# A change to a kernel

A Trainium2 kernel in raw Bass. Each change is traced through the code before it is run; then its result is given, and at the end why.

## The inputs

From the reference program:

~~~python
D_MODEL = 1024
BATCH = 1
SEQ = 256
DEPTH = 2
HEAD_DIM = 64
H_MLA = 8
H_MOBA = 8
MLA_WIDTH = H_MLA * HEAD_DIM
MOBA_WIDTH = H_MOBA * HEAD_DIM
D_MIX = MLA_WIDTH + MOBA_WIDTH
Q_LORA = 256
KV_LORA = 128
NOPE_DIM = 64
ROPE_DIM = 32
V_DIM = HEAD_DIM
QK_DIM = NOPE_DIM + ROPE_DIM
ROPE_THETA = 10000.0
MOBA_BLOCK = 256
MOBA_TOPK = 3
Q_BLOCK = 128
MOBA_Q_CHUNK = 64
N_BUCKETS = 32
REL_MAX_DIST = 4096
EPS = 1e-6
IN_SPLITS = (Q_LORA, KV_LORA, ROPE_DIM, MLA_WIDTH, MOBA_WIDTH, MOBA_WIDTH, MOBA_WIDTH, MOBA_WIDTH)
IN_OFFSETS = (Q_LORA,
              Q_LORA + KV_LORA,
              Q_LORA + KV_LORA + ROPE_DIM,
              Q_LORA + KV_LORA + ROPE_DIM + MLA_WIDTH,
              Q_LORA + KV_LORA + ROPE_DIM + MLA_WIDTH + MOBA_WIDTH,
              Q_LORA + KV_LORA + ROPE_DIM + MLA_WIDTH + 2 * MOBA_WIDTH,
              Q_LORA + KV_LORA + ROPE_DIM + MLA_WIDTH + 3 * MOBA_WIDTH)
GRID_W = 64
BLOCK = 128
NA_HEADS = 8
NA_ROW_K = 8
NA_COL_K = 16
def setup_inputs(seed=0):
    out = dict(first_inputs(seed))
    for name, value in second_inputs(seed + 1).items():
        if name != "x":
            out[name + "_2"] = value
    return out
def setup_inputs(seed=0):
    import zlib
    import numpy as np
    out = dict(_drawn_inputs(seed))
    spreads = {}
    factors = {'norm_g': 4.2,
     'b_ada': 2.977,
     'mla_q_norm_g': 8.0,
     'mla_kv_norm_g': 3.878,
     'mla_q_g': 8.0,
     'mla_k_g': 8.0,
     'moba_q_g': 8.0,
     'moba_k_g': 8.0,
     'sw_sink_2': 21.624,
     'ffn2_post_g_2': 9.765,
     'ffn1_pre_g_2': 6.285,
     'ffn1_post_g_2': 8.0,
     'mix_pre_g_2': 2.815,
     'diff_lambda_k1_2': 7.085,
     'diff_subln_g_2': 4.478,
     'b_gate_2': 5.745,
     'mix_post_g_2': 4.425}
    for name, (base, spread) in spreads.items():
        noise = np.random.default_rng([zlib.crc32(name.encode()), seed]).standard_normal(out[name].shape)
        drawn = base * np.exp(spread * noise) if base else spread * noise
        out[name] = __import__('jax').numpy.asarray(drawn.astype(out[name].dtype))
    for name, factor in factors.items():
        out[name] = (out[name] * factor).astype(out[name].dtype)
    return out
~~~

## The kernel

This version passes the check below. Parts that the changes do not touch are left out, as marked.

~~~python
from collections import deque
from contextlib import ExitStack
import numpy as np
import concourse.bass as bass
from concourse import mybir
F = mybir.dt.float32
R = mybir.dt.float32r
I32 = mybir.dt.int32
ALU = mybir.AluOpType
ACT = mybir.ActivationFunctionType
AX = mybir.AxisListType.X
DM = 1024
# ... lines 13 to 16 left out
NRAW = 6
NW = 5
AHEAD = 3
STAG = 3
NSTAT = 896
C_ID, C_CAUS, C_SW, C_NA, C_COS, C_SIN, C_INV, C_ZERO, C_ONE, C_OH = (
# ... lines 23 to 59 left out
    def up(self, kind, *what):
        self.count[kind] = self.value[(kind, *what)] = self.count.get(kind, 0) + 1
        return self.sem(kind), 1
    def landed(self, kind, *what):
        self.count[kind] = self.value[(kind, *what)] = self.count.get(kind, 0) + 16
        return self.sem(kind), 16
    def at(self, kind, *what):
        return self.sem(kind), self.value[(kind, *what)] if self.known else 1
# ... lines 68 to 70 left out
    def then_inc(self, *a):
        return self
# ... lines 73 to 79 left out
    def wait_ge(self, sem, value):
        if self.seen.get(sem.name, 0) < value:
            self.seen[sem.name] = value
            self.e.wait_ge(sem, value)
class Side:
    def __init__(self):
        self.todo, self.left, self.rate, self.credit = deque(), 0, 1.0, 0.0
    def add(self, steps, n):
        self.todo.append([steps, n])
        self.left += n
    def over(self, chunks):
        self.rate, self.credit = self.left / chunks, 0.0
    def one(self):
        first = self.todo[0]
        next(first[0])
        first[1] -= 1
        self.left -= 1
        if not first[1]:
            self.todo.popleft()
    def mix(self, steps, n):
        old, m = deque(self.todo), self.left
        self.todo, self.left = deque(), 0
        def both():
            for i in range(max(n, m)):
                if i < n:
                    next(steps)
                    yield
                if i < m:
                    next(old[0][0])
                    old[0][1] -= 1
                    if not old[0][1]:
                        old.popleft()
                    yield
        self.add(both(), n + m)
    def fill(self):
        self.credit += self.rate
        while self.credit >= 1 and self.left:
            self.credit -= 1
            self.one()
        if not self.left:
            self.credit = 0.0
    def drain(self):
        while self.left:
            self.one()
# ... lines 124 to 127 left out
        self.n += 1
        return self.items[(self.n - 1) % len(self.items)]
# ... lines 130 to 143 stand in the diff
    tail = min(tail, len(chunks) - head)
    return [chunks[:head]] + [[c] for c in chunks[head:len(chunks) - tail]] + [chunks[len(chunks) - tail:]]
# ... lines 146 to 158 left out
def build(nc, d, out, ctx):
    def sb(name, shape, dt=F, where=ctx):
        return where.enter_context(nc.sbuf_tensor(name, shape, dt))
    sig = Signals(lambda name: ctx.enter_context(nc.semaphore(name)))
    up, at, landed = sig.up, sig.at, sig.landed
    banks = [ctx.enter_context(nc.psum_tensor(f"pb{i}", [128, 512], F))[:, :] for i in range(8)]
    raw = [sb(f"raw{i}", [128, 1024]) for i in range(NRAW)]
    wh = [sb(f"wh{i}", [128, 1024], R) for i in range(NW)]
    wl = [sb(f"wl{i}", [128, 1024], R) for i in range(NW)]
    xt_h, xt_l = sb("xt_h", [128, 8, 256], R), sb("xt_l", [128, 8, 256], R)
    h = sb("h", [128, 2, DM])
    cst = sb("cst", [128, C_OH])
# ... lines 171 to 175 left out
    b1 = ExitStack()
# ... lines 177 to 180 left out
    mk = sb("mk", [128, 2, 768], F, b1)
    qkv = sb("qkv", [128, 2, 1536], F, b1)
    sg = sb("sg", [128, 2, DM], F, b1)
    qt = sb("qt", [128, 8, 256], F, b1)
    kt = sb("kt", [128, 8, 256], F, b1)
    mbias = sb("mbias", [128, 8, 256], F, b1)
    ob = sb("ob", [128, 2, DM], F, b1)
    xc_h, xc_l = sb("xc_h", [128, 3, 256], R, b1), sb("xc_l", [128, 3, 256], R, b1)
# ... lines 189 to 195 stand in the diff
    krg = sb("krg", [128, 2, 64], F, b1)
    dg = sb("dg", [128, 512], F, b1)
# ... lines 198 to 204 stand in the diff
    b1.close()
    b2 = ExitStack()
    ctx.enter_context(b2)
    th2 = [sb(f"ti{i}", [128, 512], F, b2) for i in range(3)]
    ring = [sb(f"ring{i}", [128, DM], F, b2) for i in range(2)]
# ... lines 210 to 254 left out
    def stat(n, *name):
        if name not in stat_of:
            stat_of[name] = stat_of.get("next", 0)
            stat_of["next"] = stat_of[name] + n
            assert stat_of["next"] <= NSTAT, stat_of["next"]
        return st[:, stat_of[name]:stat_of[name] + n]
# ... lines 261 to 269 stand in the diff
    def moba_unit(l):
        def f(hh, t):
            nk = 128 * (t + 1)
            return {"q": qt[half(hh), hh // 2, t * 128:t * 128 + 128], "k": kt[half(hh), hh // 2, 0:nk], "nk": nk,
# ... lines 274 to 315 left out
    NU = 8
    def pe(e):
# ... lines 318 to 324 stand in the diff
            n = a.shape[0]
            return e.transpose(o, a, ident[0:n, 0:n])
        def open_bank(i, read_by):
            if i in full:
                w.wait_ge(*at(*full[i]))
            full[i] = read_by
            return banks[i]
        def rot(*read_by):
# ... lines 333 to 343 stand in the diff
            pair_no[0] += 1
            first_bank = 2 * ((pair_no[0] - 1) % 2)
            for gi, group in enumerate(groups(nk, n, head, tail)):
                taken = [take(wv[:, c0:c0 + kk, n0:n0 + n], kk, n, ("mm", g, 1) if c0 + kk == nk else None)
                         for c0, kk in group]
                for t in range(2):
                    o = banks[first_bank + t][:, 0:n]
                    for (c0, kk), (c, hi, lo) in zip(group, taken):
                        for k in range(kk):
                            kx, final = k0 + c0 + k, c0 + k == nk - 1
                            xh, xl = (v[:, kx, t * 128:t * 128 + 128] for v in x)
                            if c0 + k == 0:
                                open_bank(first_bank + t, (by, g, t))
                            w.wait_ge(*at("xh", *key(t, kx)))
                            w.wait_ge(*at("hi", c))
                            mm(o, xh, hi[:, k, :], c0 + k == 0, False)
                            w.wait_ge(*at("lo", c))
                            mm(o, xh, lo[:, k, :], False, False)
                            w.wait_ge(*at("xl", *key(t, kx)))
                            last = mm(o, xl, hi[:, k, :], False, final)
                            if final:
                                last.then_inc(*up("mm", g, t))
                            elif t == 1 and k == kk - 1:
                                last.then_inc(*up("w", c))
                    if gi == 0 and t == 0 and between:
                        between()
                if mid and gi == 1:
# ... lines 371 to 376 stand in the diff
                b = rot(by, s, c + m - 1)
                for j in range(m):
                    for t in range(2):
                        for k in ready(c + j, t):
                            w.wait_ge(*at(*k))
                        last = tr(b[:, j * 256 + t * 128:j * 256 + t * 128 + 128], src(c + j, t))
                last.then_inc(*up("tr", s, c))
        def to_xt_rows(s, src, t, ready, m):
            for c in range(0, 8, m):
# ... lines 386 to 389 left out
                for j in range(m):
                    for k in ready(c + j):
                        w.wait_ge(*at(*k))
                    last = tr(b[:, j * 128:j * 128 + 128], src(c + j))
                last.then_inc(*up("tr", s, t, c))
        def turn_heads(s, src, nblk, width, ready):
            for j in range(0, nblk, 2):
                m = min(2, nblk - j)
                b = rot("qk", s, j)
                for i in range(m):
                    for t in range(2):
                        for k in ready(t):
                            w.wait_ge(*at(*k))
                        last = tr(b[0:width, i * 256 + t * 128:i * 256 + t * 128 + 128], src(j + i, t))
                last.then_inc(*up("tr", s, j))
        def attention(name, l, ready, vready):
            line = UNITS[name, l]
            a = (name, l)
            for k in range(NU + 3):
                if 2 <= k <= NU + 1:
# ... lines 410 to 419 left out
                    for j in range(nj):
                        for c in range(nk // 128):
                            last = tr(b[:, j * 256 + c * 128:j * 256 + c * 128 + 128],
                                      p[:, j * 256 + c * 128:j * 256 + c * 128 + 128])
                    last.then_inc(*up("pt", *a, u))
                if k < NU:
# ... lines 426 to 429 left out
                    for j, u in enumerate(line[k][1]):
                        last = mm(b[:, j * 256:j * 256 + u["nk"]], u["q"], u["k"], True, True)
                    last.then_inc(*up("sc", *a, k))
                if k >= 3:
# ... lines 434 to 441 left out
                    for j in range(1 if name == "diff" else 2):
                        u = pr[j]
                        for c in range(u["nk"] // 128):
                            last = mm(banks[7][:, u["o"] * u["dv"]:u["o"] * u["dv"] + u["dv"]],
                                      pt[:, j * 256 + c * 128:j * 256 + c * 128 + 128], u["v"](c), c == 0,
                                      c == u["nk"] // 128 - 1)
                    last.then_inc(*up("pv", *a, i))
                yield
        def ada(tiles):
# ... lines 451 to 487 stand in the diff
        w.wait_ge(*at("rows"))
        tr(b[:, 0:126], rows[0:126, :]).then_inc(*up("rtr"))
        for _ in range(15):
            next(first)
        ps, pts = Ring(pb1), Ring(pt1)
        for l in range(NL):
            win = d["w_in"][l]
            to_xt(("x", l), lambda c, t: xn[:, t, c * 128:c * 128 + 128], 8, lambda c, t: [("xn", l, t)], by="xm")
            def xkey(t, kx):
# ... lines 497 to 505 stand in the diff
                w.wait_ge(*at("rel"))
                w.wait_ge(*at("oh"))
                mm(b[0:8, :], relb[:, :], mq[0:32, 0, 0:512], True, True).then_inc(*up("relmm"))
# ... lines 509 to 512 left out
            side.drain()
# ... lines 514 to 527 left out
            side.drain()
            turn_heads(("mlaq", l), lambda j, t: mq[:, t, j * 96:j * 96 + 96], 8, 96, lambda t: [("rope", "q", l, t)])
            turn_heads(("mlak", l), lambda j, t: mk[:, t, j * 96:j * 96 + 96], 8, 96, lambda t: [("kn", l, t)])
            side.add(attention("mla", l, [("qk", ("mlaq", l), 6), ("qk", ("mlak", l), 6)],
                               [("eva", ("kv1", l), 1)]), NU + 3)
            side.over(4)
# ... lines 534 to 548 stand in the diff
            key = lambda t, kx: (s, t, kx)
            turn_h(s, None, 0)
            wg, wd = d[w_gu][l], d[w_down][l]
            bkey = lambda t, kx: ((s, "hid", kx // 4), kx % 4 | 1)
# ... lines 553 to 632 left out
        for l in range(NL):
            for s, run in (("f1", ffn), ("mx", mixer), ("f2", ffn)):
                if run is ffn:
                    ffn((s, l), l, f"ffn{s[1]}_w_gu_2", f"ffn{s[1]}_w_down_2")
                else:
                    mixer((s, l), l)
# ... lines 639 to 645 stand in the diff
        temps = [Ring(th1), {}]
        def rot():
            turn_no[0] += 1
            return banks[4 + (turn_no[0] - 1) % 3]
# ... lines 650 to 662 stand in the diff
            temps[1][id(v)] = reader
# ... lines 664 to 669 left out
        def gemm(g, x, nk, n, evac, head=1, tail=1, between=None, mid=None):
            pair_no[0] += 1
            first_bank = 2 * ((pair_no[0] - 1) % 2)
            gs = groups(nk, n, head, tail)
            for gi, group in enumerate(gs):
# ... lines 675 to 681 left out
                stream.freed += len(group)
                if mid and gi == 1:
# ... lines 684 to 689 stand in the diff
                w.wait_ge(*at("mm", g, t))
                ac_(dst(t), ps, **kw(t)).then_inc(*up("eva", g, t))
# ... lines 692 to 695 left out
        def to_xt(s, nch, x, c0, scale=1.0):
            for c in range(0, nch, 2):
                b = rot()
                w.wait_ge(*at("tr", s, c))
# ... lines 700 to 714 left out
        def turn_heads(s, nblk, dst, width, old=None, scale=1.0):
# ... lines 716 to 723 left out
        def attention(name, l, sinks=False):
# ... lines 725 to 727 left out
            for k in range(NU + 3):
# ... lines 729 to 753 left out
                if name == "diff" and k >= 3 and (k - 3) % 4 == 3:
                    t = (k - 3) // 4
                    v = temp(("dfsq", l, t, 3))
                    w.wait_ge(*at("od", "diff", l, t))
                    for hh in range(4):
                        ac_(v[:, hh * 128:hh * 128 + 128], O[:, t, hh * 128:hh * 128 + 128], ACT.Square,
# ... lines 760 to 788 stand in the diff
                *landed("c" if name == "c" else "rows"))
        e.dma_start(cst[:, 128:], d["consts"][:, 128:C_OH]).then_inc(*landed("cst"))
        e.dma_start(h[:, :, :], d["x"].rearrange("b (t p) n -> p (b t) n", p=128)).then_inc(*landed("x"))
# ... lines 792 to 801 stand in the diff
        rot()
# ... lines 803 to 808 left out
        for _ in range(7):
            next(first)
        rows_norm(0, lambda t: ("x",))
        for _ in range(8):
            next(first)
        ps, pts, pt_read = Ring(pb1), Ring(pt1), {}
        for l in range(NL):
            if l:
                rows_norm(l, lambda t: ("hn", ("b1", 0), t, 512))
            for c in range(0, 8, 2):
                rot()
                for j in range(2):
# ... lines 821 to 830 stand in the diff
                squares(("zk", l, t), z0[:, t, 256:384], 128, [("eva", ("z", l), t)])
            if l == 0:
                b = rot()
                w.wait_ge(*at("relmm"))
                ac_(mk[0:8, 0, 0:512], b[0:8, :], scale=8.0).then_inc(*up("relb8"))
            gemm(("qb", l), XT, 8, 512, to(lambda t: qkv[:, t, 0:512]))
            for c in range(0, 3, 2):
                m = min(2, 3 - c)
                b = rot()
                w.wait_ge(*at("tr", ("c", l), c))
# ... lines 841 to 885 left out
            def silu(g, t, ps):
                v = temp(("evd", g, t))
                w.wait_ge(*at("mm", g, t))
                ac_(v[:, :], ps, ACT.Tanh, scale=0.5).then_inc(*up("tanh", g, t))
            gemm(("gmla", l), XT, 8, 512, silu)
            side.drain()
            turn_heads(("mlaq", l), 8, qt, 96, old=("od", "moba", l, 1))
            turn_heads(("mlak", l), 8, kt, 96, old=("od", "moba", l, 1), scale=gp[0:96, 2 * l + 1:2 * l + 2])
            side.add(attention("mla", l), NU + 3)
# ... lines 895 to 911 stand in the diff
        H = [[("hn", ("b1", 1), t, 512)] for t in range(2)]
# ... lines 913 to 922 left out
        def post(g, t, ps):
            s, n0 = g[0], g[-1]
            v = temp(("psq", s, t, n0))
            w.wait_ge(*at("mm", g, t))
# ... lines 927 to 1046 left out
        def lam_steps():
            for l in range(NL):
# ... lines 1049 to 1051 left out
                ac_(stat(2, "lam_e", l), stat(2, "lam_d", l), ACT.Exp).then_inc(*up("lame", l))
# ... lines 1053 to 1060 left out
        for t in range(2):
            w.wait_ge(*at(*H[t][0]))
            e.dma_start(out[0, t * 128:t * 128 + 128, :], h[:, t, :]).then_inc(*landed("out"))
# ... lines 1064 to 1070 stand in the diff
        temps = [Ring(th1), {}]
        def rot():
            turn_no[0] += 1
            return banks[4 + (turn_no[0] - 1) % 3]
        def ts(o, a, s1, s2, op0, op1):
            return e.tensor_scalar(o, a, s1, s2, op0) if op1 is None else e.tensor_scalar(o, a, s1, s2, op0, op1)
        def stt(o, a, s, b, op0, op1):
            return e.scalar_tensor_tensor(out=o, in0=a, scalar=s, in1=b, op0=op0, op1=op1)
        def tt(o, a, b, op):
            return e.tensor_tensor(o, a, b, op)
        def ttr(o, a, b, scale, init, op0, op1, acc):
# ... lines 1082 to 1096 stand in the diff
            temps[1][id(v)] = reader
            return v, before
# ... lines 1099 to 1103 left out
        def gemm(g, x, nk, n, evac, head=1, tail=1, between=None, mid=None):
            pair_no[0] += 1
            first_bank = 2 * ((pair_no[0] - 1) % 2)
            for gi, group in enumerate(groups(nk, n, head, tail)):
# ... lines 1108 to 1114 left out
                stream.freed += len(group)
                if mid and gi == 1:
# ... lines 1117 to 1122 stand in the diff
        def old_read(x):
            if id(x[0]) in last_read:
                w.wait_ge(*at(*last_read[id(x[0])]))
        def to_xt(s, nch, x, c0, scale=1.0):
            for c in range(0, nch, 2):
# ... lines 1128 to 1130 left out
                stt(x[1][:, c0 + c:c0 + c + 2, :], b.rearrange("p (c n) -> p c n", n=256), scale,
                    x[0][:, c0 + c:c0 + c + 2, :].bitcast(F), ALU.mult, ALU.subtract).then_inc(*up("xl", s, c + 1))
# ... lines 1133 to 1153 left out
        def sum_squares(name, nh, hd, src_n):
            v, _ = turn_of_temp(("ss", *name))
# ... lines 1156 to 1212 left out
        def by_sums(dst, key):
            def f(t, ps, sums):
# ... lines 1215 to 1217 left out
                e.reciprocal(rec, sums).then_inc(*up("rec", *key, t))
                w.wait_ge(*at("rec", *key, t))
# ... lines 1220 to 1236 stand in the diff
            w.wait_ge(*at("cols"))
            tt(mod[:, l, j * 4:j * 4 + 4], b[:, 0:4], cols[:, at_:at_ + 4], ALU.add).then_inc(*up("mod", l, j))
        b = rot()
        w.wait_ge(*at("ctr"))
        e.tensor_copy(cols[:, 0:8], b[:, 0:8]).then_inc(*up("ccol"))
        w.wait_ge(*at("ctanh"))
# ... lines 1243 to 1251 stand in the diff
                ts(stat(1, "rv", l, t), stat(1, "rn", l, t), 1.0 / DM, EPS, ALU.mult, ALU.add).then_inc(
                    *up("var", "rn", l, t))
            for t in range(2):
# ... lines 1255 to 1268 stand in the diff
        two_pi = 2.0 * np.pi
        p1 = float(np.float32(6.28125))
        p2 = float(np.float32(two_pi - 6.28125))
        p3 = float(np.float32(two_pi - 6.28125 - np.float64(np.float32(two_pi - 6.28125))))
        def reduce_angle(which):
# ... lines 1274 to 1276 left out
            ts(a1, a0, 1.0 / two_pi, shift, ALU.mult, ALU.add).then_inc(*up("an", which, 0))
# ... lines 1278 to 1293 left out
        def rope1(v, nh, t, key):
            wv, before = turn_of_temp(("rope", *key))
# ... lines 1296 to 1315 left out
        for l in range(NL):
            g8 = cols[:, row_of["norm_g"] + l * 8:row_of["norm_g"] + l * 8 + 8]
            w.wait_ge(*at("mod", l, 3))
            stt(ac[l][:, :], mod[:, l, 8:16], 1.0, g8, ALU.add, ALU.mult).then_inc(*up("ac", l))
            if l:
                rows_norm(l)
            for c in range(0, 8, 2):
                b = rot()
                for j in range(2):
                    v = xtmp[(c + j) % 2]
                    w.wait_ge(*at("tr", ("x", l), c))
                    w.wait_ge(*at("ac", l))
                    ts(v, b[:, j * 256:j * 256 + 256], ac[l][:, c + j:c + j + 1], mod[:, l, c + j:c + j + 1],
                       ALU.mult, ALU.add).then_inc(*up("xm", ("x", l), c + j))
                    w.wait_ge(*at("xh", ("x", l), c + j))
# ... lines 1331 to 1339 stand in the diff
                sum_squares(("zk", l, t), 1, 128, 128)
                var(1, 256, ("zq", l, t), ("ss", "zq", l, t))
                var(1, 128, ("zk", l, t), ("ss", "zk", l, t))
            for t in range(2):
                for i, (nm, a0, a1) in enumerate((("zq", 0, 256), ("zk", 256, 384))):
                    w.wait_ge(*at("rs", nm, l, t))
                    ts(z0[:, t, a0:a1], z0[:, t, a0:a1], stat(1, "rs", nm, l, t), None, ALU.mult, None).then_inc(
                        *up("zn", l, t, i))
            if l == 0:
# ... lines 1349 to 1351 left out
                w.wait_ge(*at("cst"))
# ... lines 1353 to 1385 left out
            def prep():
                for t in range(2):
                    for z in range(2):
                        v, _ = turn_of_temp(("ss", "mq", l, t, z))
# ... lines 1390 to 1403 left out
                for t in range(2):
                    v, _ = turn_of_temp(("ss", "mk", l, t))
# ... lines 1406 to 1430 left out
            def silu(g, t, ps):
                off = 0 if g[0] == "gmla" else 512
                v, _ = turn_of_temp(("evd", g, t))
                w.wait_ge(*at("tanh", g, t))
                stt(sg[:, t, off:off + 512], v[:, :], 1.0, ps, ALU.add, ALU.mult).then_inc(*up("evd", g, t))
            gemm(("gmla", l), XT, 8, 512, silu)
            side.drain()
            turn_heads(8)
            turn_heads(8)
            side.add(attention("mla", l, by_sums(lambda t: ob[:, t, 0:512], ("mla", l)), [("qsc", l, 0), ("qsc", l, 1)]),
                     NU + 3)
# ... lines 1442 to 1472 stand in the diff
        H = [[("hn", ("b1", 1), t, 512)] for t in range(2)]
        def turn_h(s, g, l, t):
            to_xt_rows(s, t, XT, 2, cscale=lambda c: col(g, 8 * l + c))
        def norm_stats(s, keep):
            for t in range(2):
# ... lines 1478 to 1481 left out
                tt(stat(1, "pre_s", s, t), ss[:, 0:1], ss[:, 1:2], ALU.add).then_inc(*up("nsum", s, t))
                w.wait_ge(*at("nsum", s, t))
                ts(stat(1, "var", "pre", s, t), stat(1, "pre_s", s, t), 1.0 / DM, EPS, ALU.mult, ALU.add).then_inc(
# ... lines 1485 to 1517 left out
        def ffn(s, l, pre):
# ... lines 1519 to 1524 left out
            def ev_gate(g, t, ps):
                n = ps.shape[1]
                v, _ = turn_of_temp(("evd", g, t))
# ... lines 1528 to 1700 left out
    def pool(e):
# ... lines 1702 to 1709 left out
        def bcast(name, l, n0, n, key, read):
# ... lines 1711 to 1715 left out
            e.dma_start(ring[i][:, 0:n], bass.AP(tensor=a.tensor, offset=a.offset + n0, ap=[[0, 128], [1, n]])
                        ).then_inc(*landed(f"ring{i}", *key))
        for name, a0, n in bc_in:
# ... lines 1719 to 1725 stand in the diff
                                                  ap=[[1, 128], [1, 1]])).then_inc(*landed("pos"))
        e.memset(cg[:, :], 1.0).then_inc(*up("cgone"))
        w.wait_ge(*at("cgone"))
        for l in range(NL):
            for j, nm in enumerate(("moba_q_g", "moba_k_g", "mla_q_g", "mla_k_g")):
                a = d[nm]
                for r in range(2 if j < 2 else 1):
                    e.dma_start(cg[64 * r:64 * r + 64, 4 * l + j:4 * l + j + 1],
                                bass.AP(tensor=a.tensor, offset=l * a.shape[1], ap=[[1, 64], [1, 1]])).then_inc(
                        *landed("cg"))
        for l in range(NL):
# ... lines 1737 to 1741 left out
            if l == 0:
                w.wait_ge(*at("relb8"))
                e.dma_start(scratch, mk[0:8, 0, 0:512]).then_inc(*landed("scr"))
                w.wait_ge(*at("scr"))
                e.dma_start(gv, bass.AP(tensor=scratch.tensor, offset=0, ap=[[1, 128], [512, 8], [1, 256]])).then_inc(
                    *landed("gv"))
            for nm in ("qb", "kb"):
                for t in range(2):
                    rstd(8, nm, l, t)
# ... lines 1751 to 1756 stand in the diff
                s = (kind, l)
# ... lines 1758 to 1760 left out
                if kind == "mx":
                    f_ = d["na_rpb_2"][l]
                    for r in range(2):
                        dst = G[64 * r:64 * r + 64, :, :].rearrange("p (h u) w -> p h u w", u=6)
                        for hh in range(8):
                            e.dma_start(dst[:, hh], bass.AP(
                                tensor=f_.tensor, offset=f_.offset + (5 - r) * 31 - 48 + 465 * hh,
                                ap=[[1, 64], [31, 6], [1, 64]])).then_inc(*landed("G", l))
# ... lines 1769 to 1789 left out
    def mg_at(n, n0, t):
# ... lines 1791 to 1800 stand in the diff
    sig.restart()
    with nc.Block() as block:
        @block.sync
        def _(e):
            sp(e)
        @block.scalar
        def _(e):
            act(e)
        @block.vector
        def _(e):
            dve(e)
        @block.gpsimd
        def _(e):
            pool(e)
        @block.tensor
        def _(e):
# ... lines 1817 to 1841 left out
~~~

## The check

Each version is built for the chip and then run in the instruction-level simulator with its race detector on. The run must end, and the outputs must be finite and agree with the reference within bounds. A version can fail by a data race, a semaphore race, a deadlock, NaN or inf, wrong values, a read of memory that it has not written, or a refusal by the build. The simulator fills memory that was never written with NaN and refuses most reads of bytes that still belong to an earlier tile. The race detector takes semaphore waits and drains, with what follows from them, as order. Queue order serves between TensorE's matmuls and transposes, except in the row-tile case below; on another engine it does not order a compute instruction's write after an earlier compute instruction's read, whatever the distance. It also counts as data races, when nothing orders them, two engines on one PSUM bank and 32-partition quadrant, reads included; two matmuls from different row tiles of one tiling mode into one bank and quadrant; and two Pool instructions in which different Q7 cores both read or both write the same 16 partitions, the cores being counted from each operand's start partition. A wait on an engine's compute instruction covers its earlier compute instructions. Most reads of SBUF or PSUM bytes last written under another tensor's name are refused, padding included.

## Change 1, to the kernel above

~~~diff
--- before.py
+++ after.py
@@ -130,14 +130,20 @@
 class Stream:
     def __init__(self, plan):
         self.plan, self.taken, self.next, self.freed = plan, 0, 0, 0
+    def lead(self, n):
+        self.next += n
+        return range(self.next - n, self.next)
     def take(self):
         c = self.taken
         self.taken += 1
         due = []
-        while self.next < len(self.plan) and self.next <= c + AHEAD and self.next - NW < self.freed:
+        while self.next < len(self.plan):
+            split = self.plan[self.next][4]
+            if split is not None and not (split <= c + AHEAD and split - NW < self.freed):
+                break
             due.append(self.next)
             self.next += 1
-        return c, due
+        return due
 def groups(nk, n, head, tail):
     per = 1024 // n
     chunks = [(c0, min(per, nk - c0)) for c0 in range(0, nk, per)]
@@ -189,7 +195,7 @@
     mod = sb("mod", [128, 2, 32], F, b1)
     pb1 = [sb(f"pb_{i}", [128, 512], F, b1) for i in range(3)]
     pt1 = [sb(f"pt_{i}", [128, 512], F, b1) for i in range(2)]
-    cst8 = sb("cst8", [128, 8, 130], R, b1)
+    acc = [sb(f"acc{i}", [128, 512], F, b1) for i in range(2)]
     rope = sb("rope", [128, 2, 64], F, b1)
     ang = sb("ang", [128, 8, 32], F, b1)
     posi = sb("posi", [128, 2], I32, b1)
@@ -198,7 +204,7 @@
     relb = sb("relb", [32, 8], F, b1)
     cg, gp = sb("cg", [128, 8], F, b1), sb("gp", [128, 4], F, b1)
     ac = [sb(f"ac{l}", [128, 8], F, b1) for l in range(NL)]
-    gate = kt[:, 0:4, :].rearrange("p a b -> p (a b)")
+    gate = mk[:, :, :].rearrange("p a b -> p (a b)")[:, 0:DM]
     xtmp = [dg[:, 0:256], dg[:, 256:512]]
     xn = ob
     gv = sg[:, :, :].rearrange("p t (h u) -> p (t h) u", u=256)
@@ -261,9 +267,13 @@
     ident = cst[:, C_ID:C_ID + 128]
     caus = cst[:, C_CAUS:C_CAUS + 256]
     halves = cols[:, 126:127]
-    ones_col = cst[0:2, C_ONE:C_ONE + 1]
+    ones_col = cst[:, C_ONE:C_ONE + 1]
     ones = cst[:, C_ONE:C_ONE + 128]
-    plan = []
+    plan, split_at = [], []
+    first_tiles = [(0, j) for j in (0, 2, 1, 3)]
+    side_tiles = {(0, 0): [(1, 0), (1, 1), (1, 2), (0, 4), (0, 5)], (0, 1): [(1, 3)], (1, 0): [(1, 4), (1, 5)], (1, 1): []}
+    ada_tiles = first_tiles + [x for k in sorted(side_tiles) for x in side_tiles[k]]
+    ada_no = {x: i for i, x in enumerate(ada_tiles)}
     def chunk_view(buf, c):
         kk, n = plan[c][1:3]
         return buf[:, 0:kk * n].rearrange("p (k n) -> p k n", n=n)
@@ -318,7 +328,8 @@
         w = Waits(e)
         side = Side()
         full = {}
-        turn_no, pair_no, c_no = [0], [0], [0]
+        later = Side()
+        turn_no, pair_no, c_no, w_no = [0], [0], [0], [0]
         def mm(o, a, b, start, stop):
             return e.matmul(o, a, b, start=start, stop=stop)
         def tr(o, a):
@@ -333,11 +344,13 @@
             turn_no[0] += 1
             return open_bank(4 + (turn_no[0] - 1) % 3, read_by)
         def take(src, kk, n, used):
-            c = c_no[0]
+            c, i = c_no[0], w_no[0]
             c_no[0] += 1
+            w_no[0] += 1
             if len(plan) == c:
-                plan.append((src, kk, n, used if used else ("w", c)))
-            return c, chunk_view(wh[c % NW], c), chunk_view(wl[c % NW], c)
+                plan.append((src, kk, n, used if used else ("w", c), i, None))
+                split_at.append(c)
+            return c, chunk_view(wh[i % NW], c), chunk_view(wl[i % NW], c)
         def gemm(g, x, k0, key, src, n0, n, by, head=1, tail=1, between=None, mid=None):
             wv = src.rearrange("(c p) n -> p c n", p=128)
             nk = wv.shape[1]
@@ -371,6 +384,7 @@
                     mid()
                 for _ in taken:
                     side.fill()
+                    later.fill()
         def to_xt(s, src, nch, ready, by="xl"):
             for c in range(0, nch, 2):
                 m = min(2, nch - c)
@@ -451,37 +465,31 @@
             for i, (l, j) in enumerate(tiles):
                 wv = d["w_ada"][l].rearrange("(c p) n -> p c n", p=128)
                 for kq in range(4):
-                    c, hi, lo = take(wv[:, 2 * kq:2 * kq + 2, j * 512:j * 512 + 512], 2, 512,
-                                     ("row", l, j) if kq == 3 else None)
-                    if kq == 0:
-                        open_bank(7, ("dgr", l, j))
-                    w.wait_ge(*at("cst8"))
-                    for k in range(2):
-                        kx = 2 * kq + k
-                        w.wait_ge(*at("hi", c))
-                        mm(banks[7], cst8[:, kx, 0:128], hi[:, k, :], kx == 0, False)
-                        w.wait_ge(*at("lo", c))
-                        last = mm(banks[7], cst8[:, kx, 1:129], lo[:, k, :], False, kx == 7)
-                    last.then_inc(*(up("row", l, j) if kq == 3 else up("w", c)))
+                    if len(plan) == c_no[0]:
+                        plan.append((wv[:, 2 * kq:2 * kq + 2, j * 512:j * 512 + 512], 2, 512, None, None, (l, j, kq)))
+                    c_no[0] += 1
                     yield
                     if kq == 0 and i:
                         turn_row(*tiles[i - 1])
                         yield
-            turn_row(*tiles[-1])
-            yield
+            if tiles:
+                turn_row(*tiles[-1])
+                yield
         def turn_row(l, j):
+            if j >= 4:
+                return
             b = rot("mod", l, j)
-            w.wait_ge(*at("dgr", l, j))
+            w.wait_ge(*at("acc", l, j, 7))
             w.wait_ge(*at("cst"))
             for f in range(4):
-                last = mm(b[:, f:f + 1], dg[0:2, f * 128:f * 128 + 128], ones_col, True, True)
+                last = mm(b[:, f:f + 1], acc[ada_no[l, j] % 2][:, f * 128:f * 128 + 128], ones_col, True, True)
             last.then_inc(*up("turn", l, j))
         pbuf = {}
         b = rot("ccol")
         w.wait_ge(*at("id"))
         w.wait_ge(*at("c"))
         tr(b[:, 0:8], rows[0:8, :]).then_inc(*up("ctr"))
-        first = ada([(0, j) for j in range(4)])
+        first = ada(first_tiles)
         for _ in range(5):
             next(first)
         b = rot("cols")
@@ -497,9 +505,8 @@
                 return ("x", l), kx
             def ckey(t, kx):
                 return ("c", l), kx
-            tiles = [(1, 4), (1, 5)] if l else [(0, 4), (0, 5)] + [(1, j) for j in range(4)]
-            side.add(ada(tiles), 5 * len(tiles))
-            side.over(16)
+            later.add(ada(side_tiles[l, 0]), 5 * len(side_tiles[l, 0]))
+            later.over(26)
             gemm(("z", l), XT, 0, xkey, win, 0, 416, "eva")
             if l == 0:
                 b = rot("relb8")
@@ -534,15 +541,20 @@
             gemm(("gmoba", l), XT, 0, xkey, win, 2464, 512, "evd")
             pair_no[0] += 1
             first_bank = 2 * ((pair_no[0] - 1) % 2)
+            later.drain()
             for j2 in range(2):
-                o = open_bank(first_bank + j2, ("gcp", l, j2))
-                w.wait_ge(*at("gdg", l, j2))
-                mm(o, ones, dg[:, :], True, True).then_inc(*up("gmm", l, j2))
-            side.drain()
+                o = open_bank(first_bank + j2, ("gate", l, j2))
+                w.wait_ge(*at("acc", l, 4 + j2, 7))
+                mm(o, ones, acc[ada_no[l, 4 + j2] % 2][:, :], True, True).then_inc(*up("turn", l, 4 + j2))
+            side.drain()
+            later.add((None for _ in range(4)), 4)
+            later.add(ada(side_tiles[l, 1]), 5 * len(side_tiles[l, 1]))
+            later.over(8)
             to_xt(("o", l), lambda c, t: ob[:, t, c * 128:c * 128 + 128], 8, lambda c, t: [("sgo", l, t)])
             for n0 in (0, 512):
                 gemm(("out", l, n0), XT, 0, lambda t, kx: (("o", l), kx | 1), d["w_out"][l], n0, 512, "evd",
                      tail=STAG if n0 else 1)
+            later.drain()
         def turn_h(s, g, t):
             to_xt_rows(s, lambda c: h[:, t, c * 128:c * 128 + 128], t, lambda c: H[t], 2)
         def ffn(s, l, w_gu, w_down):
@@ -639,7 +651,7 @@
                 H = [[("hn", (s, l), t, 512)] for t in range(2)]
     def act(e):
         w = Waits(e)
-        side = Side()
+        side, later = Side(), Side()
         stream = Stream(plan)
         turn_no, pair_no = [0], [0]
         last_read = {}
@@ -650,13 +662,14 @@
         def ac_(o, a, func=ACT.Copy, **kw):
             return e.activation(o, a, func, **kw)
         def take():
-            c, due = stream.take()
-            for c2 in due:
-                src, kk, n, _ = plan[c2]
-                w.wait_ge(*at(f"raw{c2 % NRAW}", c2))
-                if c2 >= NW:
-                    w.wait_ge(*at(*plan[c2 - NW][3]))
-                ac_(wh[c2 % NW][:, 0:kk * n], raw[c2 % NRAW][:, 0:kk * n]).then_inc(*up("hi", c2))
+            for c in stream.take():
+                src, kk, n, _, i, ada_ = plan[c]
+                if ada_:
+                    continue
+                w.wait_ge(*at(f"raw{c % NRAW}", c))
+                if i >= NW:
+                    w.wait_ge(*at(*plan[split_at[i - NW]][3]))
+                ac_(wh[i % NW][:, 0:kk * n], raw[c % NRAW][:, 0:kk * n]).then_inc(*up("hi", c))
         def turn_of_temp(reader):
             v = temps[0].get()
             before = temps[1].get(id(v))
@@ -684,6 +697,7 @@
                     mid()
                 for _ in group:
                     side.fill()
+                    later.fill()
             last_read[id(x[0])] = ("mm", g, 1)
         def to(dst, kw=lambda t: {}):
             def f(g, t, ps):
@@ -760,29 +774,23 @@
                             accum_out=stat(4, "dfss", l, t)[:, hh:hh + 1]).then_inc(*up("dfsq", l, t, hh))
                 yield
         def ada(tiles):
-            for i, (l, j) in enumerate(tiles):
+            for i in range(len(tiles)):
                 for kq in range(4):
-                    take()
-                    stream.freed += 1
-                    if kq == 3:
-                        w.wait_ge(*at("row", l, j))
-                        if dg_read:
-                            w.wait_ge(*at(*dg_read[0]))
-                        ac_(dg[0:2, :], banks[7][0:2, :]).then_inc(*up("dgr", l, j))
                     yield
                     if kq == 0 and i:
-                        rot()
-                        dg_read[:] = [("turn", *tiles[i - 1])]
+                        turn_row(*tiles[i - 1])
                         yield
-            rot()
-            dg_read[:] = [("turn", *tiles[-1])]
-            yield
+            if tiles:
+                turn_row(*tiles[-1])
+                yield
+        def turn_row(l, j):
+            if j < 4:
+                rot()
         def squares(what, src, n, ready):
             v = temp(("ss", *what))
             for k in ready:
                 w.wait_ge(*at(*k))
             ac_(v[:, 0:n], src, ACT.Square).then_inc(*up("sq", *what))
-        dg_read = []
         e.dma_start(ident, d["consts"][:, C_ID:C_ID + 128]).then_inc(*landed("id"))
         for name, r0, n in rows_in:
             e.dma_start(rows[r0:r0 + n, :], d[name].rearrange("l (c p) -> (l c) p", p=128)).then_inc(
@@ -792,10 +800,8 @@
         rot()
         w.wait_ge(*at("ccol"))
         ac_(stat(8, "c_t"), cols[:, 0:8], ACT.Tanh, scale=0.5).then_inc(*up("ctanh"))
-        w.wait_ge(*at("csil"))
-        w.wait_ge(*at("cz"))
-        ac_(cst8[:, :, 1], stat(8, "c_silu")).then_inc(*up("chi"))
-        first = ada([(0, j) for j in range(4)])
+        stream.lead(16)
+        first = ada(first_tiles)
         for _ in range(5):
             next(first)
         e.dma_start(mq[0:32, 0, 0:512], d["consts"][0:32, C_OH:C_END]).then_inc(*landed("oh"))
@@ -821,10 +827,8 @@
                     w.wait_ge(*at("xm", ("x", l), c + j))
                     old_read(XT)
                     ac_(xt_h[:, c + j, :], xtmp[(c + j) % 2]).then_inc(*up("xh", ("x", l), c + j))
-            dg_read[:] = [("xl", ("x", l), 7)]
-            tiles = [(1, 4), (1, 5)] if l else [(0, 4), (0, 5)] + [(1, j) for j in range(4)]
-            side.add(ada(tiles), 5 * len(tiles))
-            side.over(16)
+            later.add(ada(side_tiles[l, 0]), 5 * len(side_tiles[l, 0]))
+            later.over(26)
             gemm(("z", l), XT, 8, 416, to(lambda t: z0[:, t, :]))
             for t in range(2):
                 squares(("zq", l, t), z0[:, t, 0:256], 256, [("eva", ("z", l), t)])
@@ -895,17 +899,17 @@
             side.over(4)
             gemm(("gmoba", l), XT, 8, 512, silu)
             pair_no[0] += 1
-            first_bank = 2 * ((pair_no[0] - 1) % 2)
-            side.drain()
-            w.wait_ge(*at("od", "mla", l, 1))
-            for j2 in range(2):
-                w.wait_ge(*at("gmm", l, 1))
-                ac_(gate[:, j2 * 512:j2 * 512 + 512], banks[first_bank + j2]).then_inc(*up("gcp", l, j2))
+            later.drain()
+            side.drain()
+            later.add((None for _ in range(4)), 4)
+            later.add(ada(side_tiles[l, 1]), 5 * len(side_tiles[l, 1]))
+            later.over(8)
             to_xt(("o", l), 8, XT, 0)
             def temp_only(g, t, ps):
                 turn_of_temp(("hn", ("b1", l), t, g[2]))
             for n0 in (0, 512):
                 gemm(("out", l, n0), XT, 8, 512, temp_only, tail=STAG if n0 else 1)
+            later.drain()
         temps[:] = [Ring(th2), {}]
         ps, pts, pt_read = Ring(pb2), Ring(pt2), {}
         rkeep = Ring(rk)
@@ -1064,7 +1068,7 @@
         w.wait_ge(sig.sem("out"), 32)
     def dve(e):
         w = Waits(e)
-        side = Side()
+        side, later = Side(), Side()
         stream = Stream(plan)
         turn_no, pair_no = [0], [0]
         last_read = {}
@@ -1082,15 +1086,34 @@
             return e.tensor_tensor_reduce(out=o, in0=a, in1=b, scale=scale, scalar=init, op0=op0, op1=op1,
                                           accum_out=acc)
         def take():
-            c, due = stream.take()
-            for c2 in due:
-                src, kk, n, _ = plan[c2]
-                w.wait_ge(*at("hi", c2))
-                if c2 >= NW:
-                    w.wait_ge(*at(*plan[c2 - NW][3]))
-                w.wait_ge(*at(f"raw{c2 % NRAW}", c2))
-                tt(wl[c2 % NW][:, 0:kk * n], raw[c2 % NRAW][:, 0:kk * n], wh[c2 % NW][:, 0:kk * n].bitcast(F),
-                   ALU.subtract).then_inc(*up("lo", c2))
+            for c in stream.take():
+                src, kk, n, _, i, ada_ = plan[c]
+                if ada_:
+                    weigh(c)
+                    continue
+                w.wait_ge(*at("hi", c))
+                if i >= NW:
+                    w.wait_ge(*at(*plan[split_at[i - NW]][3]))
+                w.wait_ge(*at(f"raw{c % NRAW}", c))
+                tt(wl[i % NW][:, 0:kk * n], raw[c % NRAW][:, 0:kk * n], wh[i % NW][:, 0:kk * n].bitcast(F),
+                   ALU.subtract).then_inc(*up("lo", c))
+        def weigh(c):
+            l, j, kq = plan[c][5]
+            i = ada_no[l, j]
+            for k in range(2):
+                kx = 2 * kq + k
+                v = chunk_view(raw[c % NRAW], c)[:, k, :]
+                weight = stat(8, "c_silu")[:, kx:kx + 1]
+                if kx == 0:
+                    w.wait_ge(*at(f"raw{c % NRAW}", c))
+                    if i >= 2:
+                        w.wait_ge(*at("turn", *ada_tiles[i - 2]))
+                    ts(acc[i % 2][:, :], v, weight, None, ALU.mult, None).then_inc(*up("acc", l, j, kx))
+                else:
+                    w.wait_ge(*at(f"raw{c % NRAW}", c))
+                    w.wait_ge(*at("acc", l, j, kx - 1))
+                    stt(acc[i % 2][:, :], v, weight, acc[i % 2][:, :], ALU.mult, ALU.add).then_inc(
+                        *up("acc", l, j, kx))
         def turn_of_temp(reader):
             v = temps[0].get()
             before = temps[1].get(id(v))
@@ -1117,6 +1140,7 @@
                     mid()
                 for _ in group:
                     side.fill()
+                    later.fill()
             last_read[id(x[0])] = ("mm", g, 1)
         def nothing(g, t, ps):
             pass
@@ -1220,17 +1244,18 @@
                 tt(heads(dst(t), 64), heads(ps, 64), over_heads(rec, 8, 64), ALU.mult).then_inc(*up("od", *key, t))
             return f
         def ada(tiles):
-            for i, (l, j) in enumerate(tiles):
+            for i in range(len(tiles)):
                 for kq in range(4):
-                    take()
-                    stream.freed += 1
                     yield
                     if kq == 0 and i:
                         turn_row(*tiles[i - 1])
                         yield
-            turn_row(*tiles[-1])
-            yield
+            if tiles:
+                turn_row(*tiles[-1])
+                yield
         def turn_row(l, j):
+            if j >= 4:
+                return
             b = rot()
             at_ = row_of["b_ada"] + l * 24 + j * 4
             w.wait_ge(*at("turn", l, j))
@@ -1243,9 +1268,8 @@
         stt(stat(8, "c_s"), stat(8, "c_t"), 1.0, cols[:, 0:8], ALU.add, ALU.mult).then_inc(*up("cs"))
         w.wait_ge(*at("cs"))
         ts(stat(8, "c_silu"), stat(8, "c_s"), 0.5, None, ALU.mult, None).then_inc(*up("csil"))
-        w.wait_ge(*at("chi"))
-        tt(cst8[:, :, 0], stat(8, "c_silu"), cst8[:, :, 1].bitcast(F), ALU.subtract).then_inc(*up("cst8"))
-        first = ada([(0, j) for j in range(4)])
+        w.wait_ge(*at("csil"))
+        first = ada(first_tiles)
         def rows_norm(l):
             for t in range(2):
                 w.wait_ge(*at("rsq", l, t))
@@ -1255,14 +1279,20 @@
                 w.wait_ge(*at("rs", "rn", l, t))
                 ts(xn[:, t, :], h[:, t, :], stat(1, "rs", "rn", l, t), None, ALU.mult, None).then_inc(
                     *up("xn", l, t))
+        for c in stream.lead(5):
+            weigh(c)
         for _ in range(5):
             next(first)
         b = rot()
         w.wait_ge(*at("rtr"))
         e.tensor_copy(cols[:, 8:126], b[:, 8:126]).then_inc(*up("cols"))
+        for c in stream.lead(5):
+            weigh(c)
         for _ in range(7):
             next(first)
         rows_norm(0)
+        for c in stream.lead(6):
+            weigh(c)
         for _ in range(8):
             next(first)
         angi = ang[:, 4, :].bitcast(I32)
@@ -1331,9 +1361,8 @@
                     old_read(XT)
                     tt(xt_l[:, c + j, :], v, xt_h[:, c + j, :].bitcast(F), ALU.subtract).then_inc(
                         *up("xl", ("x", l), c + j))
-            tiles = [(1, 4), (1, 5)] if l else [(0, 4), (0, 5)] + [(1, j) for j in range(4)]
-            side.add(ada(tiles), 5 * len(tiles))
-            side.over(16)
+            later.add(ada(side_tiles[l, 0]), 5 * len(side_tiles[l, 0]))
+            later.over(26)
             gemm(("z", l), XT, 8, 416, nothing)
             for t in range(2):
                 sum_squares(("zq", l, t), 1, 256, 256)
@@ -1442,31 +1471,34 @@
             side.over(4)
             gemm(("gmoba", l), XT, 8, 512, silu)
             pair_no[0] += 1
-            w.wait_ge(*at("mod", l, 5))
-            for j2 in range(2):
-                if j2:
-                    w.wait_ge(*at("gmm", l, 0))
-                for j in range(4):
-                    jj = 16 + j2 * 4 + j
-                    last = ts(dg[:, j * 128:j * 128 + 128], ident, mod[:, l, jj:jj + 1], None, ALU.mult, None)
-                last.then_inc(*up("gdg", l, j2))
-            side.drain()
+            first_bank = 2 * ((pair_no[0] - 1) % 2)
+            later.drain()
+            side.drain()
+            later.add((None for _ in range(4)), 4)
+            later.add(ada(side_tiles[l, 1]), 5 * len(side_tiles[l, 1]))
+            later.over(8)
             for t in range(2):
                 w.wait_ge(*at("od", "mla", l, t))
                 w.wait_ge(*at("evd", ("gmoba", l), t))
                 stt(ob[:, t, :], ob[:, t, :], 0.5, sg[:, t, :], ALU.mult, ALU.mult).then_inc(*up("sgo", l, t))
             to_xt(("o", l), 8, XT, 0)
+            for j2 in range(2):
+                v = gate[:, j2 * 512:j2 * 512 + 512]
+                w.wait_ge(*at("turn", l, 4 + j2))
+                w.wait_ge(*at("bgate", l))
+                tt(v, banks[first_bank + j2], v, ALU.add).then_inc(*up("gate", l, j2))
             def out_(g, t, ps):
                 n0 = g[2]
                 v = temp(("hn", ("b1", l), t, n0))
                 w.wait_ge(*at("mm", g, t))
-                w.wait_ge(*at("gcp", l, 1))
+                w.wait_ge(*at("gate", l, 1))
                 tt(v[:, :], ps, gate[:, n0:n0 + 512], ALU.mult).then_inc(*up("evd", g, t))
                 w.wait_ge(*at("evd", g, t))
                 tt(h[:, t, n0:n0 + 512], h[:, t, n0:n0 + 512], v[:, :], ALU.add).then_inc(
                     *up("hn", ("b1", l), t, n0))
             for n0 in (0, 512):
                 gemm(("out", l, n0), XT, 8, 512, out_, tail=STAG if n0 else 1)
+            later.drain()
         temps[:] = [Ring(th2), {}]
         ps, p_read = Ring(pb2), {}
         rkeep, bring = Ring(rk), Ring((0, 1))
@@ -1719,7 +1751,6 @@
             e.dma_start(bc[:, a0:a0 + n], bass.AP(tensor=d[name].tensor, offset=0, ap=[[0, 128], [1, n]])).then_inc(
                 *landed("bc"))
         e.memset(cols[:, 126:128], -0.5).then_inc(*up("half"))
-        e.memset(cst8[:, :, :].bitcast(F), 0.0).then_inc(*up("cz"))
         e.dma_start(relb[:, :], d["rel_bias"]).then_inc(*landed("rel"))
         for t in range(2):
             e.dma_start(posi[:, t:t + 1], bass.AP(tensor=d["positions"].tensor, offset=128 * t,
@@ -1751,6 +1782,10 @@
             for nm in ("mq", "mk"):
                 for t in range(2):
                     rstd(8, nm, l, t)
+            b_ = d["b_ada"][l]
+            w.wait_ge(*at("tr", ("mlak", l), 6))
+            e.dma_start(gate, bass.AP(tensor=b_.tensor, offset=b_.offset + 2 * DM, ap=[[0, 128], [1, DM]])).then_inc(
+                *landed("bgate", l))
         before = ("b1", 1)
         for l in range(NL):
             for kind in ("f1", "mx", "f2"):
@@ -1791,10 +1826,14 @@
         return (4 * n + 2 * (n0 // 512) + t) % 3
     def sp(e):
         w = Waits(e)
-        for c, (src, kk, n, _) in enumerate(plan):
+        for c, (src, kk, n, _, _, _) in enumerate(plan):
             if c >= NRAW:
-                w.wait_ge(*at("hi", c - NRAW))
-                w.wait_ge(*at("lo", c - NRAW))
+                old = plan[c - NRAW][5]
+                if old:
+                    w.wait_ge(*at("acc", *old[:2], 2 * old[2] + 1))
+                else:
+                    w.wait_ge(*at("hi", c - NRAW))
+                    w.wait_ge(*at("lo", c - NRAW))
             e.dma_start(chunk_view(raw[c % NRAW], c), src).then_inc(*landed(f"raw{c % NRAW}", c))
     for engine in (pe, act, dve, pool, sp):
         engine(Trial())
~~~

### Trace

1. Hunks in order.
- `Stream`: `lead` added; `take` issues ada entries freely, gates split entries by `plan[next][4]`.
- Buffers: `cst8` goes, `acc` (2 x [128,512] F) arrives; `gate` moves from `kt` to the first 1024 columns of `mk`.
- `ones_col` becomes 128 rows; `first_tiles`, `side_tiles`, `ada_no` added.
- PE: `later` side; slots indexed by split number `i`; ada matmuls on bank 7 removed; `turn_row` reads `acc`; gate matmuls read `acc` with `ones`.
- ACT: skips ada chunks; loses the `dgr`, `chi` and `gcp` work.
- DVE: `weigh` accumulates into `acc`; `gdg` goes; the gate add comes after `to_xt`.
- Pool: loses the `cz` memset; loads the gate bias into `gate`.
- SP: waits `acc` for ada chunks.

2. Space. `cst8` held 8*130*4 = 4160 bytes, `acc` holds 2*2048 = 4096. Use falls by 64 bytes.

3. Arithmetic. `weigh` gives acc[p,n] = sum over kx of silu[p,kx]*W[kx*128+p,n]. `mm(b[:, f:f+1], acc[...][:, f*128:...], ones_col)` has K=128, M=128, N=1, and sums over p. The gate's `mm(o, ones, acc)` puts the same sum on every partition, 512 fp32 columns, one bank. The bias offset 2*DM matches j=4,5 (4*512 = 2048). All operands are fp32 in SBUF, outputs in PSUM. `ones` was already a 128x128 operand, and `turn_row` waits `cst`. The values agree.

4. Does `plan` stay consistent? PE's trial runs first and appends 6-tuples; `split_at` maps split i to plan index. ACT leads 16; DVE leads 5+5+6 = 16, the four first tiles of four chunks. `first` yields 16 chunks + 3 turns + 1 last = 20 steps: PE 5+15, ACT and DVE 5+7+8. The counts match.

5. Does the startup block? DVE's second lead reaches (0,1,0), number 2, waiting `turn` (0,0); PE needs only acc (0,0,7), from the first lead, and `cst`. The third lead reaches (0,3,0), number 3, waiting `turn` (0,2), whose acc came in the second lead. Banks: ccol 4, cols 5, (0,0) 6, (0,2) 4, (0,1) 5, (0,3) 6; each prior reader is issued earlier on DVE. `mod` (0,3) is counted last, so `ac` waiting for it covers all four tiles.

6. Could lookahead block DVE in layer 0? `later` has 5 tiles, 25 steps over 26 chunks. Credit 25/26 gives no step after split 1, then step m after split m+1. Steps: (1,0) 1-4; (1,1,0) 5, turn (1,0) 6, then 7-9; (1,2,0) 10, turn (1,1) 11; (0,4,0) 15, turn (1,2) 16; (0,5,0) 20. Chunk (1,2,0) stands after split 11, so DVE meets it at take 8 (8+3). Its number 6 waits for number 4, turn (1,0), which PE issues after split 7. Splits 1-4 are `z`, 5-8 `qb`, taken singly, so DVE has finished its fill for split 7. PE needs acc (1,0,7), met at take 2, and older bank readers. Likewise (0,4,0) at take 13 needs turn (1,1) after split 12, and (0,5,0) at take 18 needs turn (1,2) after split 17. The margin is one chunk and closes; some gemms in that stretch are left out, but a projection wider than one chunk is printed as taken singly by default.

7. Does (1,3), number 9, wait on the gate's `turn` (0,4) too early? After the gate, 4 empty steps + 5 over 8 chunks is rate 1.125. Chunks o0 to o3 take the empty steps; (1,3,0) follows o4, met at take o1. PE issued the gate matmuls before `out`, so their acc inputs, at most after split 25 and due by take 22, are already issued. Fills at o5, o6 and o7 run kq 1, 2, then 3 and the turn: 9 steps in all. Layer 1: (1,4) waits `turn` (0,5), (1,5) waits `turn` (1,3), both older. The empty ada leaves an entry with count 0 in `later`, but once the four empty steps are done `left` is 0 and `one` is never called on that entry.

8. Raw buffers. SP rewrites slot c%6 after `acc` kx=2kq+1, or `hi` and `lo`. The acc wait covers the earlier kx of the chunk, since a wait on an engine's compute instruction covers its earlier compute instructions. DVE waits `raw` before each read. The next DMA on a raw semaphore begins only after its consumer signalled, so no two DMAs fill one count together, the hazard the Trainium skill's DMA page describes.

9. `acc` hazards. Each kx>0 waits kx-1, as the skill's VectorE page demands for same-engine read-after-write. kx=0 waits the PE turn of number i-2, which itself waited kx=7. First reads of `c_silu` follow the `csil` wait.

10. Is `gate` in `mk` ordered? The bias DMA waits `("tr", ("mlak", l), 6)`, recorded by `turn_heads` at j=6; PE waited `kn` for both t there, and PE completes in order. DVE's add waits `bgate` and `turn` (l,5); `out_` waits `gate` (l,1). In layer 1 DVE, which fills `mk` again, has waited `evd` after each gate read. The layer 0 scratch read of `mk` is closed by Pool's `scr` wait. Bytes stay under the name `mk`. The lines that fill `mk` are left out.

11. Gate banks. `open_bank(first_bank + j2, ("gate", l, j2))` records the new reader; `out` at n0=0 takes the other pair and n0=512 returns, waiting `gate`, issued on DVE before `out`. ACT's old copy is gone, so one engine reads these banks. `pair_no` rises once on each engine.

12. Removed waits. ACT's `od mla` guarded its write into `kt`, now gone; `to_xt` follows `tr`, hence `sgo` and `od`. The `dg_read` waits guarded `dg` as row store; `dg` now holds only `xtmp`, where the wait on `xh` of the next column covers the `xl` two columns back. Bank 7 loses only the ada user. The `cz` memset's only consumer was `cst8`. Every printed use of `row`, `dgr`, `gmm`, `gcp` and `gdg` leaves together.

13. Forecast. No fault was met. The riskiest access is the bias DMA into `mk`, closed by the wait on `("tr", ("mlak", l), 6)`; next is the one-chunk margin on `acc` reuse, closed by `turn` on PE being issued after the preceding split. The version is expected to pass, with residual doubt in the omitted lines.

Verdict before the run: it passes the check (chance of passing: 82 in 100).

### Result

The version passed the check. It also gave the right result on a Trainium2 chip.

## Why change 1 passed

A near version deadlocked:

~~~text
DeadlockException: Deadlock detected!
simulate(): machine quiescent with 23 timeline(s) still parked — deadlock:
  core 0 I-1901: parked on SemWait { wait: SyncWait { sync_type: semaphore, id: 131, ant_name: Some("s_top"), wait_mode: sem_ge_imm, wait_value: Some(27), wait_reg: None }, receive_overhead_ns: 8 }
  core 0 I-213: parked on SemWait { wait: SyncWait { sync_type: semaphore, id: 105, ant_name: Some("s_acc"), wait_mode: sem_ge_imm, wait_value: Some(66), wait_reg: None }, receive_overhead_ns: 0 }
[cut]
~~~

From that version to this one:

~~~diff
--- before.py
+++ after.py
@@ -272,5 +272,5 @@
     plan, split_at = [], []
     first_tiles = [(0, j) for j in (0, 2, 1, 3)]
-    side_tiles = {(0, 0): [(1, 0), (1, 1), (0, 4), (0, 5)], (0, 1): [(1, 2), (1, 3)], (1, 0): [(1, 4), (1, 5)], (1, 1): []}
+    side_tiles = {(0, 0): [(1, 0), (1, 1), (1, 2), (0, 4), (0, 5)], (0, 1): [(1, 3)], (1, 0): [(1, 4), (1, 5)], (1, 1): []}
     ada_tiles = first_tiles + [x for k in sorted(side_tiles) for x in side_tiles[k]]
     ada_no = {x: i for i, x in enumerate(ada_tiles)}
@@ -548,7 +548,7 @@
                 mm(o, ones, acc[ada_no[l, 4 + j2] % 2][:, :], True, True).then_inc(*up("turn", l, 4 + j2))
             side.drain()
-            later.add((None for _ in range(2)), 2)
+            later.add((None for _ in range(4)), 4)
             later.add(ada(side_tiles[l, 1]), 5 * len(side_tiles[l, 1]))
-            later.over(7)
+            later.over(8)
             to_xt(("o", l), lambda c, t: ob[:, t, c * 128:c * 128 + 128], 8, lambda c, t: [("sgo", l, t)])
             for n0 in (0, 512):
@@ -902,7 +902,7 @@
             later.drain()
             side.drain()
-            later.add((None for _ in range(2)), 2)
+            later.add((None for _ in range(4)), 4)
             later.add(ada(side_tiles[l, 1]), 5 * len(side_tiles[l, 1]))
-            later.over(7)
+            later.over(8)
             to_xt(("o", l), 8, XT, 0)
             def temp_only(g, t, ps):
@@ -1475,7 +1475,7 @@
             later.drain()
             side.drain()
-            later.add((None for _ in range(2)), 2)
+            later.add((None for _ in range(4)), 4)
             later.add(ada(side_tiles[l, 1]), 5 * len(side_tiles[l, 1]))
-            later.over(7)
+            later.over(8)
             for t in range(2):
                 w.wait_ge(*at("od", "mla", l, t))
~~~

`acc` has two buffers, so `weigh` waits for `*at("turn", *ada_tiles[i - 2])`. A tile that reuses a gate tile's buffer must not reach DVE before PE can issue the gate matmuls after `gmoba`.

Here (1,3) is number 9 and waits for number 7, (0,4). Four empty steps plus five over eight chunks put its first chunk after out chunk o4. With `AHEAD = 3` DVE meets it at take o1, after its gate adds have already waited for both gate turns. `later.add((None for _ in range(4)), 4)`, `later.over(8)` and the move of (1,2) keep this right.

In the near version (1,2) was number 8 and waited for number 6, again (0,4). Twelve steps over seven chunks put its first chunk after o1, met at the third of `gmoba`'s four takes. DVE then stopped with five of eleven MLA attention steps run, while PE must finish `gmoba` and its attention fills before the gate. The message fits: `s_acc` 66 = 8*8 + 2, the end of chunk (1,2,0), which SP awaits to refill a raw slot. The `s_top` wait is likely on a DVE attention result; its lines are left out and the DVE and PE entries are cut. The rule is the code's own queue order.

The trace in hindsight. Step 7 decided it: the first chunk of (1,3) follows o4, is met at take o1, and its wait on `turn` (0,4) is served by gate matmuls issued before `out`. The recount agrees: rate 9/8 gives the fifth step at o4, and the remaining four steps by o7. Step 6's one-chunk margin also recounts: (1,2,0) follows split 11, is met at take 8, and turn (1,0) comes after split 7. That step rested on left-out gemms being taken singly, and step 10 on left-out lines that fill `mk`; the passing result settles both for this version. The separate chip result was right as well.

To carry over. When a lookahead stream reuses a two-deep accumulator, find the take at which each entry is met and check that the freeing instruction on the other engine needs nothing queued behind that entry.
